# A change to a kernel

A Trainium2 kernel in Tile. Each change is traced through the code before it is run; then its result is given, and at the end why.

## The inputs

From the reference program:

~~~python
D_MODEL = 1024
BATCH = 1
SEQ = 1024
DEPTH = 1
DEC_BATCH = 8
DEC_SEQ = 4
PAST_LEN = 8192
PAGE_SIZE = 128
MIX_WIDTH = D_MODEL
A_WIDTH = MIX_WIDTH // 2
B_WIDTH = MIX_WIDTH - A_WIDTH
A_HEAD_DIM = 128
A_KEY_DIM = 128
A_HEADS = A_WIDTH // A_HEAD_DIM
A_QK = A_HEADS * A_KEY_DIM
CONV_WIDTH = 31
CHUNK = 64
EPS = 1e-6
IN_WIDTH = A_QK + A_QK + A_WIDTH + A_WIDTH + 2 * B_WIDTH + B_WIDTH
kernel_name = "hymba_hgrn2_conformer_conv_step"
_drawn_inputs = setup_inputs
def setup_inputs(seed: int = 0) -> dict:
    key = jax.random.key(seed)
    ks = jax.random.split(key, 16)
    f32 = jnp.float32
    return {
        "x_prompt": jax.random.normal(ks[0], (BATCH, SEQ, D_MODEL), f32),
        "x_sample": jax.random.normal(ks[1], (DEC_BATCH, DEC_SEQ, D_MODEL), f32),
        "state_hgrn": 0.5 * jax.random.normal(ks[2], (DEPTH, DEC_BATCH, A_HEADS, A_KEY_DIM, A_HEAD_DIM), f32),
        "state_conv": 0.5 * jax.random.normal(ks[3], (DEPTH, DEC_BATCH, CONV_WIDTH - 1, B_WIDTH), f32),
        "norm_in_g": 1.0 + 0.05 * jax.random.normal(ks[4], (DEPTH, D_MODEL), f32),
        "w_in": jax.random.normal(ks[5], (DEPTH, D_MODEL, IN_WIDTH), f32) * D_MODEL ** -0.5,
        "lb_logits": 0.5 * jax.random.normal(ks[6], (DEPTH + 1, A_QK), f32),
        "hgrn_norm_g": 1.0 + 0.05 * jax.random.normal(ks[7], (DEPTH, A_HEAD_DIM), f32),
        "b_glu": 0.02 * jax.random.normal(ks[8], (DEPTH, 2 * B_WIDTH), f32),
        "conv_w": jax.random.normal(ks[9], (DEPTH, CONV_WIDTH, B_WIDTH), f32) * CONV_WIDTH ** -0.5,
        "conv_b": 0.02 * jax.random.normal(ks[10], (DEPTH, B_WIDTH), f32),
        "ln_g": 1.0 + 0.05 * jax.random.normal(ks[11], (DEPTH, B_WIDTH), f32),
        "ln_b": 0.02 * jax.random.normal(ks[12], (DEPTH, B_WIDTH), f32),
        "w_out": jax.random.normal(ks[13], (DEPTH, MIX_WIDTH, D_MODEL), f32) * MIX_WIDTH ** -0.5,
        "final_norm_g": 1.0 + 0.05 * jax.random.normal(ks[14], (D_MODEL,), f32),
    }
def setup_inputs(seed=0):
    import zlib
    import numpy as np
    out = dict(_drawn_inputs(seed))
    spreads = {}
    factors = {'hgrn_norm_g': 2.821, 'b_glu': 2.808, 'conv_b': 5.86, 'ln_g': 4.094, 'ln_b': 8.0}
    for name, (base, spread) in spreads.items():
        noise = np.random.default_rng([zlib.crc32(name.encode()), seed]).standard_normal(out[name].shape)
        drawn = base * np.exp(spread * noise) if base else spread * noise
        out[name] = __import__('jax').numpy.asarray(drawn.astype(out[name].dtype))
    for name, factor in factors.items():
        out[name] = (out[name] * factor).astype(out[name].dtype)
    return out
~~~

## The kernel

This version passes the check below. Parts that the changes do not touch are left out, as marked.

~~~python
import math
from contextlib import ExitStack
from functools import partial
import concourse.bass as bass
import concourse.tile as tile
from concourse import mybir
from concourse.masks import make_identity
F32 = mybir.dt.float32
BF16 = mybir.dt.bfloat16
F32R = mybir.dt.float32r
U8 = mybir.dt.uint8
I32 = mybir.dt.int32
AF = mybir.ActivationFunctionType
ALU = mybir.AluOpType
AX = mybir.AxisListType
P = 128
D = 1024
SEQ = 1024
NB = 8
NS = 4
ST = NB * NS
TOK = SEQ + ST
MB = 352
KO = 8
H = 4
CW = 31
PAD = CW - 1
UW = PAD + SEQ
UEND = UW + NB * (PAD + NS)
EPS = 1e-6
LB_MIN = 0.02
VPOS = 4
LEAD = 10.0
HU = 3
NWARM = 12
X1 = 2
LHP = 2000
HP = 3000
BQ, BF, BI, BZA, BGA, BGB, BZB = 0, 4, 8, 12, 16, 20, 24
C_HG = 0
C_BGLU = 1
C_CW = 9
C_CB = C_CW + 4 * CW
C_LNG = C_CB + 4
C_LNB = C_LNG + 4
C_LOG = C_LNB + 4
C_END = C_LOG + 8
LEVELS = (64, 32, 16, 8, 4, 2, 1)
NMASK = 2 + len(LEVELS)
class Clock:
    def __init__(self, eng, cost):
        self.eng, self.cost, self.ns = eng, cost, 0.0
    def __getattr__(self, name):
        f = getattr(self.eng, name)
        def g(*a, **k):
            self.ns += self.cost(name, a, k)
            return f(*a, **k)
        return g
def _free(ap):
    n = 1
    for d in ap.shape[1:]:
        n *= d
    return n
def _dve_ns(name, a, k):
    n = _free(a[0])
    return 90 + n / 0.96 * (2 if "scan" in name else 1)
def _pe_ns(name, a, k):
    rhs = k.get("rhs")
    n = _free(a[0])
    if rhs is None:
        return 109
    return max(107, n / 2.4) if rhs.dtype == F32R else max(60, 4 * n / 2.4)
def emit(nc, tc, h, fast, flag_out=None):
    HW = 6 if fast else 5
    with ExitStack() as ctx:
        pool = ctx.enter_context(tc.tile_pool(name="sb%d" % fast, bufs=1))
        psp = ctx.enter_context(
            tc.tile_pool(name="ps%d" % fast, bufs=1, space=bass.MemoryType.PSUM)
        )
        def sb(shape, tag, bufs=1, dt=F32):
            return pool.tile(shape, dt, tag=tag, name=tag, bufs=bufs)
        def big(dt=F32, w=TOK):
            return pool.tile([P, 4, w], dt, tag="big", name="big", bufs=6)
        def bank(tag, bufs):
            return psp.tile([P, 512], F32, tag=tag, name=tag, bufs=bufs)
        def mmbank():
            return bank("mm", 4)
        def aux():
            return bank("aux", 2)
        S = nc.scalar
        V, T = Clock(nc.vector, _dve_ns), Clock(nc.tensor, _pe_ns)
        ident = sb([P, P], "ident")
        make_identity(nc, ident)
        eps = sb([P, 1], "eps")
        nc.vector.memset(eps, EPS)
        avgr = sb([P, P], "avg", dt=F32R)
        avg = avgr.bitcast(F32)
        av = sb([P, P], "st", 5)
        nc.vector.memset(av, 1.0 / P)
        nc.vector.tensor_copy(avgr, av)
        xT = [[big(F32R) for _ in range(2)] for _ in range(2)]
        wih = big(F32R, D).rearrange("p a (b n) -> p (a b) n", n=512)
        wil = []
        gin = sb([P, D], "u", 2)
        vt = sb([P, 8, 512], "vt")
        vs = sb([P, P], "vs")
        xsT = sb([P, KO, ST], "ho", 2)
        X = {"raw": 1, "u": 2, "wh": 2, "qkg": 5}
        XTAG = ("raw", "u", "wh", "wh", "raw", "qkg", "u", "wh", "qkg")
        def load_x(tb):
            n = P if tb < 8 else ST
            xr = sb([P, D], XTAG[tb], X[XTAG[tb]])
            src = h["xp"][tb * P : (tb + 1) * P, :] if tb < 8 else h["xs"]
            nc.sync.dma_start(xr[0:n, :], src)
            return xr, n
        def prep_x(tb, xr, n):
            sq = sb([P, 1], "ss", 4)
            junk = sb([P, D], "hw", HW, BF16)
            S.activation(junk[0:n, :], xr[0:n, :], AF.Square, accum_out=sq[0:n, :])
            S.activation(sq[0:n, :], sq[0:n, :], AF.Ln, bias=eps[0:n, :], scale=1.0 / D)
            S.activation(sq[0:n, :], sq[0:n, :], AF.Exp, scale=-0.5)
            V.scalar_tensor_tensor(
                xr[0:n, :], xr[0:n, :], sq[0:n, :], gin[0:n, :], ALU.mult, ALU.mult
            )
            for hf in range(2):
                tp = aux() if hf else mmbank()
                for k in range(4):
                    ko = hf * 4 + k
                    T.transpose(
                        tp[:, k * n : (k + 1) * n],
                        xr[0:n, ko * P : (ko + 1) * P],
                        ident[0:n, 0:n],
                    )
                src = tp[:, 0 : 4 * n].rearrange("p (k t) -> p k t", t=n)
                hi = xT[0][hf][:, :, tb * P : tb * P + n]
                S.copy(hi, src)
                if tb == 8:
                    S.copy(xsT[:, 4 * hf : 4 * hf + 4, :], src)
                V.tensor_tensor(
                    xT[1][hf][:, :, tb * P : tb * P + n], src, hi.bitcast(F32), ALU.subtract
                )
        def v_block(tb):
            ps = bank(("ops", "ptps")[tb % 2], 1)
            i = 0
            for ko in range(KO):
                for a, b in ((0, 0), (0, 1), (1, 0)):
                    T.matmul(
                        ps,
                        lhsT=xT[a][ko // 4][:, ko % 4, tb * P : (tb + 1) * P],
                        rhs=wih[:, ko, :] if b == 0 else wil[ko // 2][:, ko % 2, :],
                        start=(i == 0),
                        stop=(i == 23),
                    )
                    i += 1
            S.copy(vt[:, tb, :], ps)
        def col_tiles(ps, n, first, last, lhsT, w):
            for j in range(4):
                T.matmul(
                    ps[j * ST : (j + 1) * ST, 0:n],
                    lhsT=lhsT,
                    rhs=w(j),
                    start=first,
                    stop=last,
                    tile_position=(0, j * ST),
                )
        S.preload_act_table_set("natural_log_exp_and_others")
        warm = mmbank()
        for _ in range(NWARM):
            T.matmul(warm[:, 0:P], lhsT=avg, rhs=avg, start=True, stop=True)
        xs = {0: load_x(0)}
        nc.sync.dma_start(gin, h["gin"].partition_broadcast(P))
        wrs = []
        for j in range(4):
            wr = sb([P, 2, 512], "wraw" if j < 2 else "wl", 2)
            nc.sync.dma_start(wr, h["wi"][:, 2 * j : 2 * j + 2, :])
            wrs.append(wr)
            if j == X1:
                xs[1] = load_x(1)
        xs[8] = load_x(8)
        prep_x(0, *xs[0])
        for j in range(4):
            dst = wih[:, 2 * j : 2 * j + 2, :]
            S.copy(dst, wrs[j])
            wil.append(sb([P, 2, 512], "qkg", 5, F32R))
            V.tensor_tensor(wil[j], wrs[j], dst.bitcast(F32), ALU.subtract)
            if j == X1:
                prep_x(1, *xs[1])
        prep_x(8, *xs[8])
        vps = mmbank()
        for j in range(4):
            for k in range(2):
# ... lines 192 to 201 left out
        for tb in range(2, 8):
# ... lines 203 to 222 left out
        nc.gpsimd.memset(rsts, 1.0)
        nc.gpsimd.memset(rsts.rearrange("p (c t) -> p c t", t=NS)[:, :, 0:1], 0.0)
        pts = [sb([P, 2, P], "pt%d" % i) for i in range(2)]
        for t in pts:
            nc.gpsimd.memset(t, 0.0)
        qzs = [sb([P, NB * (ST + NS)], "qz%d" % i) for i in range(1)]
        for t in qzs:
            nc.gpsimd.memset(t, 0.0)
        bones = sb([P, P], "bones")
        nc.sync.dma_start(bones, h["bones"])
        ptss = sb([P, ST], "pts")
        nc.gpsimd.memset(ptss, 0.0)
# ... lines 235 to 239 left out
        lt = sb([P, 12], "lt")
        V.tensor_tensor(lt[:, 0:4], l0, l1, ALU.max)
        V.tensor_tensor(lt[:, 4:8], l0, lt[:, 0:4], ALU.subtract)
        V.tensor_tensor(lt[:, 8:12], l1, lt[:, 0:4], ALU.subtract)
# ... lines 244 to 251 left out
        wv4 = cols[:, C_CW : C_CW + 4 * CW].rearrange("p (c j) -> p c j", j=CW)
        V.tensor_tensor(
            wsum.rearrange("p (c j) -> p c j", j=15), wv4[:, :, 0:30:2], wv4[:, :, 1:30:2], ALU.add
        )
        V.tensor_tensor(
            cb2, cols[:, C_CB : C_CB + 4], cols[:, C_CB : C_CB + 4], ALU.add
        )
        def load_w(blk):
            with tc.high_priority(HP):
                wr = sb([P, KO, P], "wraw", 2)
                nc.sync.dma_start(wr, h["win"][blk])
                hi = sb([P, KO, P], "wh", 2, F32R)
                lo = sb([P, KO, P], "wl", 2, F32R)
                S.copy(hi, wr)
                V.tensor_tensor(lo, wr, hi.bitcast(F32), ALU.subtract)
            return hi, lo
        def after(ins, prev):
            tc.add_manual_dep(
                getattr(ins, "ins", ins),
                getattr(prev, "ins", prev).name,
                mybir.DependencyInfo(mybir.DependencyClass.NoSync, mybir.DependencyReason.DATA),
                reason="activation table sets in batches",
            )
        def lnexp_after(prev):
            after(S.preload_act_table_set("natural_log_exp_and_others"), prev)
        bg = []
        hq = []
        hdone = set()
        def step(q):
            while q:
                try:
                    next(q[0])
                    return
                except StopIteration:
                    q.pop(0)
        def drain(n=1):
            for _ in range(n):
                step(bg)
        def pump():
            for _ in range(HU):
                step(hq)
            while bg and V.ns < T.ns + LEAD * 1000:
                step(bg)
        def project(w, evac, ndrain, nbs=(2, 0, 1), more=()):
            pss = []
            for nb in range(3):
                ps = mmbank()
                i = 0
                for ko in range(KO):
                    for a, b in ((0, 0), (0, 1), (1, 0)):
                        T.matmul(
                            ps[:, 0:MB],
                            lhsT=w[b][:, ko, :],
                            rhs=xT[a][ko // 4][:, ko % 4, nb * MB : (nb + 1) * MB],
                            start=(i == 0),
                            stop=(i == 23),
                        )
                        i += 1
                pss.append(ps)
                if nb < 2 and ndrain:
                    pump()
            with tc.high_priority(HP):
                last = None
                for nb in nbs:
                    for ins in evac(nb, pss[nb][:, 0:MB]):
                        if last is not None:
                            after(ins, last)
                        last = ins
                for f in more:
                    ins = f()
                    after(ins, last)
                    last = ins
                if last is not None:
                    lnexp_after(last)
            if ndrain:
                pump()
        def act_into(dst, func, bias=0.0):
            def f(nb, ps):
                return [S.activation(dst[:, nb * MB : (nb + 1) * MB], ps, func, bias=bias)]
            return f
        cv = big()
        late = {}
        def hgrn(hd, q, k, g):
            vcols = slice(hd * P, (hd + 1) * P)
            rows = slice(hd * ST, (hd + 1) * ST)
            ptps = late["ptps"]
            st = None
            for hf in range(2):
                c0 = hf * 512
                gv = g[:, c0 : c0 + 512]
                qv = q[:, c0 : c0 + 512]
                kv = k[:, c0 : c0 + 512]
                def hw():
                    return sb([P, 512], "hw", HW)
                def rel(blk, idx, src=gv, n=512, mk=hw):
                    d = mk()
                    v = src.rearrange("p (c t) -> p c t", t=blk)
                    V.tensor_tensor(
                        d.rearrange("p (c t) -> p c t", t=blk),
                        v,
                        v[:, :, idx : idx + 1].to_broadcast([P, n // blk, blk]),
                        ALU.subtract,
                    )
                    return d
                def level(hs, src=gv, n=512, mk=hw, qq=qv, kk=kv):
                    blk = 2 * hs
                    d = rel(blk, hs - 1, src, n, mk)
                    d3 = d.rearrange("p (c t) -> p c t", t=blk)
                    q3 = qq.rearrange("p (c t) -> p c t", t=blk)
                    k3 = kk.rearrange("p (c t) -> p c t", t=blk)
                    l, r = slice(0, hs), slice(hs, blk)
                    S.activation(d3[:, :, l], d3[:, :, l], AF.Exp, scale=-1.0)
                    S.activation(d3[:, :, r], d3[:, :, r], AF.Exp)
                    V.tensor_tensor(d3[:, :, l], d3[:, :, l], k3[:, :, l], ALU.mult)
                    V.tensor_tensor(d3[:, :, r], d3[:, :, r], q3[:, :, r], ALU.mult)
                    return d
                def base(blk, idx, src=gv, n=512, mk=hw, qq=qv, kk=kv):
                    d = rel(blk, idx, src, n, mk)
                    kb = mk()
                    S.activation(kb, d, AF.Exp, scale=-1.0)
                    S.activation(d, d, AF.Exp)
                    V.tensor_tensor(kb, kb, kk, ALU.mult)
                    V.tensor_tensor(d, d, qq, ALU.mult)
                    return d, kb
                def masked(dst, src, m):
                    V.copy_predicated(dst, m, src)
                eg = sb([P, 4], "eg", 2)
                S.activation(eg, gv.rearrange("p (c t) -> p c t", t=P)[:, :, P - 1], AF.Exp)
                ki = hw()
                for c in range(4):
                    S.activation(
                        ki[:, c * P : (c + 1) * P],
                        gv[:, c * P : (c + 1) * P],
                        AF.Exp,
                        bias=gv[:, (c + 1) * P - 1 : (c + 1) * P],
                        scale=-1.0,
                    )
# ... lines 389 to 392 left out
                kT = sb([P, 512], "ho", 2)
# ... lines 394 to 503 left out
            def sm():
                return sb([P, ST], "sm", 8)
# ... lines 506 to 612 left out
            lo = sb([P, 512], "ho", 2, F32R)
            hi = sb([P, 512], "ho", 2, F32R)
# ... lines 615 to 626 left out
        def conv(c, u):
            y = cv[:, c, 0:SEQ]
            def tap(j):
                return cols[:, C_CW + c * CW + j : C_CW + c * CW + j + 1]
            us = u[:, UW:UEND].rearrange("p (b t) -> p b t", t=PAD + NS)
            wv = cols[:, C_CW + c * CW : C_CW + (c + 1) * CW]
            ys = cv[:, c, SEQ:TOK].rearrange("p (b t) -> p t b", t=NS)
            for t2 in range(0, NS, 2):
                pr = sb([P, 2, NB, CW], "cq", 2)
                for t in range(2):
                    V.tensor_tensor(
                        pr[:, t],
                        us[:, :, t2 + t : t2 + t + CW],
                        wv.unsqueeze(1).to_broadcast([P, NB, CW]),
                        ALU.mult,
                    )
                V.tensor_reduce(ys[:, t2 : t2 + 2], pr, axis=AX.X, op=ALU.add)
            V.tensor_scalar(
                cv[:, c, SEQ:TOK], cv[:, c, SEQ:TOK], cols[:, C_CB + c : C_CB + c + 1], None, ALU.add
            )
            yield
# ... lines 648 to 653 left out
            cb = cols[:, C_CB + c : C_CB + c + 1]
            S.activation(q0, uo[:, 15:527], AF.Identity, bias=cb, scale=tap(30))
            S.activation(q1, ue[:, 15:527], AF.Copy, scale=tap(29))
            yield
            for i in range(14, -1, -1):
                lo = 15 - i
                for acc, src, w in (
                    (q0[:, lo:], uo[:, 15 : 527 - lo], tap(2 * i)),
                    (q1[:, lo - 1 :], ue[:, 15 : 527 - lo + 1], tap(2 * i + 1)),
                ):
                    if i == 14 and acc.shape[-1] == 512:
                        continue
                    V.scalar_tensor_tensor(acc, src, w, acc, ALU.mult, ALU.add)
                    yield
            V.tensor_tensor(sm, ue[:, 15:527], sm, ALU.add)
            S.activation(r, sm, AF.Identity, bias=cb2[:, c : c + 1], scale=tap(30))
            V.tensor_tensor(r, r, q0, ALU.subtract)
            yield
            V.tensor_tensor(r[:, 1:], r[:, 1:], q1[:, 0:511], ALU.subtract)
            V.tensor_tensor(q0, q0, q1, ALU.add)
            yield
            for i in range(14, -1, -1):
                lo = 15 - i
                w2 = wsum[:, c * 15 + i : c * 15 + i + 1]
                V.scalar_tensor_tensor(
                    r[:, lo:], sm[:, 0 : 512 - lo], w2, r[:, lo:], ALU.mult, ALU.add
                )
                yield
        def glu_evac(u, func, bias):
            us = u[:, UW:UEND].rearrange("p (b t) -> p b t", t=PAD + NS)
            def f(nb, ps):
                n = min(MB, SEQ - nb * MB)
                parts = [(u[:, PAD + nb * MB : PAD + nb * MB + n], ps[:, 0:n])]
                if n < MB:
                    parts.append((us[:, :, PAD:], ps[:, n:MB].rearrange("p (b t) -> p b t", t=NS)))
                out = []
                for dst, src in parts:
                    if func is not None:
                        out.append(S.activation(dst, src, func, bias=bias))
                    else:
                        V.scalar_tensor_tensor(dst, src, bias, dst, ALU.add, ALU.mult)
                return out
            return f
        order = []
        ORD = "gb0 ga0 gb1 ga1 f0 q0 f1 q1 gb2 ga2 f2 q2 gb3 ga3 f3 q3"
        order = [(t[:-1], int(t[-1])) for t in ORD.split()]
        order += [("za", c) for c in range(4)] + [("zb", c) for c in range(4)]
        base_of = {"gb": BGB, "ga": BGA, "f": BF, "q": BQ, "za": BZA, "zb": BZB}
        ws = [load_w(base_of[order[0][0]] + order[0][1])]
        cur = {}
        def silu_tile():
            return sb([P, TOK], "qkg", 5)
        ln_state = {"done": []}
        def mean(ps, hi, lo):
            T.matmul(ps, lhsT=avgr, rhs=hi, start=True, stop=False)
            T.matmul(ps, lhsT=avgr, rhs=lo, start=False, stop=True)
        def ln_pre():
            s = sb([P, TOK], "qkg", 5)
            V.tensor_tensor(s, cv[:, 0, :], cv[:, 1, :], ALU.add)
            V.tensor_tensor(s, s, cv[:, 2, :], ALU.add)
            ln_state["s"] = s
        zb = []
        def ln_main():
            s = ln_state["s"]
            for nb in range(3):
                cs = slice(nb * MB, (nb + 1) * MB)
                with tc.high_priority(LHP):
                    V.tensor_tensor(s[:, cs], s[:, cs], cv[:, 3, cs], ALU.add)
                    mp = bank("ptps", 1)
                    hi, lo = (sb([P, MB], "cq", 2, F32R) for _ in range(2))
                    S.activation(hi, s[:, cs], AF.Copy, scale=0.25)
                    V.scalar_tensor_tensor(
                        lo, s[:, cs], 0.25, hi.bitcast(F32), ALU.mult, ALU.subtract
                    )
                    mean(mp[:, 0:MB], hi, lo)
                    V.tensor_tensor(
                        cv[:, :, cs],
                        cv[:, :, cs],
                        mp[:, 0:MB].unsqueeze(1).to_broadcast([P, 4, MB]),
                        ALU.subtract,
                    )
                    sq = sb([P, 4, MB], "u", 2)
                    S.activation(sq, cv[:, :, cs], AF.Square, scale=0.5)
                    V.tensor_tensor(sq[:, 0:2], sq[:, 0:2], sq[:, 2:4], ALU.add)
                    V.tensor_tensor(sq[:, 0], sq[:, 0], sq[:, 1], ALU.add)
                    vp = aux()
                    hi, lo = (sb([P, MB], "cq", 2, F32R) for _ in range(2))
                    S.copy(hi, sq[:, 0])
                    V.tensor_tensor(lo, sq[:, 0], hi.bitcast(F32), ALU.subtract)
                    mean(vp[:, 0:MB], hi, lo)
                    r = sq[:, 1]
                    S.activation(r, vp[:, 0:MB], AF.Ln, bias=eps)
                    S.activation(r, r, AF.Exp, scale=-0.5)
                    V.tensor_tensor(
                        cv[:, :, cs],
                        cv[:, :, cs],
                        r.unsqueeze(1).to_broadcast([P, 4, MB]),
                        ALU.mult,
                    )
                ln_state["done"].append(nb)
                yield
        def ln_silu(c, nb):
            cs = slice(nb * MB, (nb + 1) * MB)
            return S.activation(
                cv[:, c, cs],
                cv[:, c, cs],
                AF.Silu,
                bias=cols[:, C_LNB + c : C_LNB + c + 1],
                scale=cols[:, C_LNG + c : C_LNG + c + 1],
            )
        def ln_gate(nb, cs=range(4)):
            ts = slice(nb * MB, (nb + 1) * MB)
            for c in cs:
                V.tensor_tensor(cv[:, c, ts], cv[:, c, ts], zb[c][:, ts], ALU.mult)
        for i, (kind, c) in enumerate(order):
            if i == VPOS:
                t0 = T.ns
                for tb in range(8):
                    v_block(tb)
                T.ns = t0
                ptps = bank("ptps", 1)
                V.memset(ptps, 0.0)
                late["ptps"] = ptps
                mixa = late["mixa"] = big()
            if i + 1 < len(order):
                ws.append(load_w(base_of[order[i + 1][0]] + order[i + 1][1]))
            w = ws.pop(0)
            nd = 1
            if kind == "gb":
                u = sb([P, 4 * MB], "u", 2)
                nc.gpsimd.memset(u[:, 0:PAD], 0.0)
                nc.sync.dma_start(
                    u[:, UW:UEND].rearrange("p (b t) -> p b t", t=PAD + NS)[:, :, 0:PAD], h["sc"][c]
                )
                cur["u"] = u
                project(
                    w, glu_evac(u, AF.Sigmoid, cols[:, C_BGLU + 4 + c : C_BGLU + 5 + c]), nd
                )
            elif kind == "ga":
                u = cur["u"]
                project(w, glu_evac(u, None, cols[:, C_BGLU + c : C_BGLU + c + 1]), nd)
                nc.sync.dma_start(h["o_cp"][c], u[:, SEQ:UW])
                nc.sync.dma_start(
                    h["o_cs"][c],
                    u[:, UW:UEND].rearrange("p (b t) -> p b t", t=PAD + NS)[:, :, NS:],
                )
                bg.append(conv(c, u))
                if c == 3:
                    def lnp():
                        ln_pre()
                        yield
                    bg.insert(len(bg) - 1, lnp())
                    bg.append(ln_main())
            elif kind == "f":
                kt = sb([P, TOK], "qkg", 5)
                g = sb([P, TOK], "qkg", 5)
                project(w, act_into(kt, AF.Sigmoid), nd)
                S.activation(g, kt, AF.Ln, bias=lb[:, c : c + 1], scale=omlb[:, c : c + 1])
                S.activation(
                    kt, kt, AF.Identity, bias=omlb[:, c : c + 1], scale=nomlb[:, c : c + 1]
                )
                for hf in range(4):
                    gs = g[:, hf * 256 : hf * 256 + 256]
                    V.tensor_tensor_scan(gs, rst, gs, 0.0, ALU.mult, ALU.add)
                gs = g[:, SEQ:TOK]
                V.tensor_tensor_scan(gs, rsts, gs, 0.0, ALU.mult, ALU.add)
                cur["kt"], cur["g"] = kt, g
            elif kind == "q":
                q = sb([P, TOK], "qkg", 5)
                project(w, act_into(q, AF.Silu), nd)
                hq.append(hgrn(c, q, cur["kt"], cur["g"]))
            elif kind == "za":
                z = silu_tile()
                project(w, act_into(z, AF.Silu), nd)
                while c not in hdone:
                    step(hq)
                V.tensor_tensor(mixa[:, c, :], mixa[:, c, :], z, ALU.mult)
            else:
                z = silu_tile()
                zb.append(z)
                if c == 2:
                    while not ln_state["done"]:
                        step(bg)
                    n0 = len(ln_state["done"])
                    project(
                        w,
                        act_into(z, AF.Silu),
                        nd,
                        more=[partial(ln_silu, j, nb) for nb in range(n0) for j in range(4)],
                    )
                    for nb in range(n0):
                        ln_gate(nb, range(3))
                elif c == 3:
                    drain(1000)
                    project(
                        w,
                        act_into(z, AF.Silu),
                        0,
                        (0, 1, 2),
                        more=[partial(ln_silu, j, nb) for nb in range(n0, 3) for j in range(4)],
                    )
                    for nb in range(3):
                        ln_gate(nb, range(3, 4) if nb < n0 else range(4))
                else:
                    project(w, act_into(z, AF.Silu), nd)
            if kind == "ga" and c == 0:
                V.ns = T.ns
        if flag_out is not None:
            lmin = sb([P, 1], "lmin")
            V.tensor_reduce(lmin, lb, axis=AX.X, op=ALU.min)
            fp = aux()
            T.matmul(fp[0:1, 0:P], lhsT=lmin, rhs=ident, start=True, stop=True)
            fm = sb([1, 1], "fm")
            V.tensor_reduce(fm, fp[0:1, 0:P], axis=AX.X, op=ALU.min)
            V.tensor_scalar(flag_out, fm, LB_MIN, None, ALU.is_lt)
        wo = []
        hi0 = pool.tile([P, 4, D], F32R, tag="vt", name="vt", bufs=1)
        hi1 = lo1 = None
        for ko in range(KO):
            tag, bufs = ("raw", 1) if ko % 3 == 2 else ("wraw", 2)
            wr = sb([P, D], tag, bufs)
            nc.sync.dma_start(wr, h["wo"][:, ko, :])
            if ko < 4:
                hi = hi0[:, ko, :]
                los = [
                    sb([P, 512], *(("hw", HW) if ko < 3 else ("cq", 2)), F32R)
                    for _ in range(2 if fast or ko != 2 else 1)
                ]
                if len(los) < 2:
                    los.append(sb([P, 512], "qkg", 5, F32R))
            else:
                if ko == 4:
                    hi1 = big(F32R, D)
                    lo1 = big(F32R, D)
                hi = hi1[:, ko - 4, :]
                los = [lo1[:, ko - 4, 0:512], lo1[:, ko - 4, 512:D]]
            S.copy(hi, wr)
            if ko < 4:
                for j in range(2):
                    js = slice(512 * j, 512 * j + 512)
                    V.tensor_tensor(los[j], wr[:, js], hi[:, js].bitcast(F32), ALU.subtract)
            else:
                V.tensor_tensor(lo1[:, ko - 4, :], wr, hi.bitcast(F32), ALU.subtract)
            wo.append((hi, los))
        gfin = sb([P, D], "qkg", 5)
        nc.sync.dma_start(gfin, h["gfin"].partition_broadcast(P))
        def newton(y, v):
            V.scalar_tensor_tensor(v, y, y, v, ALU.mult, ALU.mult)
            V.tensor_scalar(v, v, -0.5, 1.5, ALU.mult, ALU.add)
            V.tensor_tensor(y, y, v, ALU.mult)
        def sample_out():
            ops_s = bank("ops", 1)
            for ko in range(KO):
                hi, los = wo[ko]
                m = (mixa if ko < 4 else cv)[:, ko % 4, SEQ:TOK]
                parts = (
                    lambda q: hi.bitcast(F32)[:, q * 256 : (q + 1) * 256],
                    lambda q: los[q // 2].bitcast(F32)[:, q % 2 * 256 : q % 2 * 256 + 256],
                )
                for i, w in enumerate(parts):
                    col_tiles(ops_s, 256, ko == 0 and i == 0, ko == KO - 1 and i == 1, m, w)
            ys = sb([P, 256], "ho", 2)
            nc.sync.dma_start(ys, h["xs4"])
            gs = sb([P, 256], "rst")
            nc.sync.dma_start(gs, h["gfin4"])
            V.tensor_tensor(ys, ops_s[:, 0:256], ys, ALU.add)
            sq = sb([P, 1], "ss", 4)
            junk = sb([P, 512], "ho", 2)
            S.activation(junk[:, 0:256], ys, AF.Square, accum_out=sq)
            sp = aux()
            T.matmul(sp[:, 0:1], lhsT=bones, rhs=sq, start=True, stop=True)
            sq = sb([P, 1], "ss", 4)
            v0 = sb([P, 1], "ss", 4)
# ... lines 927 to 931 left out
            nc.sync.dma_start(h["o_ys"], ys)
        def split_mix(tb):
            ts = slice(tb * P, (tb + 1) * P)
            hi = sb([P, KO, P], "wh", 2, F32R)
            lo = sb([P, KO, P], "wl", 2, F32R)
            for gi, m in enumerate((mixa, cv)):
                hv = hi[:, 4 * gi : 4 * gi + 4, :]
                S.copy(hv, m[:, :, ts])
                V.tensor_tensor(
                    lo[:, 4 * gi : 4 * gi + 4, :], m[:, :, ts], hv.bitcast(F32), ALU.subtract
                )
            return hi, lo
        def out_mm(ps, mix, half, ko):
            hi, lo = mix
            whi, wlo = wo[ko]
            for j, (a, w) in enumerate(
                ((hi, whi[:, half * 512 : half * 512 + 512]), (hi, wlo[half]),
                 (lo, whi[:, half * 512 : half * 512 + 512]))
            ):
                T.matmul(
                    ps,
                    lhsT=a[:, ko, :],
                    rhs=w,
                    start=(ko == 0 and j == 0),
                    stop=(ko == KO - 1 and j == 2),
                )
        xres = {}
        def finish(tb, pss):
            if tb % 4 == 0:
                xres["t"] = big(w=D)
                nc.sync.dma_start(
                    xres["t"], h["xp"][tb * P : (tb + 4) * P, :].rearrange("(b p) d -> p b d", p=P)
                )
            xr = xres["t"][:, tb % 4, :]
            y = sb([P, D], "qkg", 5)
            sqs = sb([P, 2], "ss2", 4)
            sq = sb([P, 1], "ss", 4)
            v0 = sb([P, 1], "ss", 4)
            for half in range(2):
                hs = slice(half * 512, half * 512 + 512)
                V.tensor_tensor(y[:, hs], pss[half], xr[:, hs], ALU.add)
                S.activation(xr[:, hs], y[:, hs], AF.Square, accum_out=sqs[:, half : half + 1])
                V.tensor_tensor(y[:, hs], y[:, hs], gfin[:, hs], ALU.mult)
                if half == 0:
                    V.tensor_scalar(v0, sqs[:, 0:1], 1.0 / D, EPS, ALU.mult, ALU.add)
            S.activation(sq, sqs[:, 1:2], AF.Ln, bias=v0, scale=1.0 / D)
            S.activation(sq, sq, AF.Exp, scale=-0.5)
            V.scalar_tensor_tensor(v0, sqs[:, 1:2], 1.0 / D, v0, ALU.mult, ALU.add)
            newton(sq, v0)
            for half in range(2):
                hs = slice(half * 512, half * 512 + 512)
                if half == 0:
                    S.activation(y[:, hs], y[:, hs], AF.Copy, scale=sq)
                else:
                    V.tensor_scalar(y[:, hs], y[:, hs], sq, None, ALU.mult)
                nc.sync.dma_start(h["o_yp"][tb * P : (tb + 1) * P, hs], y[:, hs])
        mixes = [split_mix(0), split_mix(1)]
        pss = [[mmbank(), mmbank()] for _ in range(2)]
        for kos in (range(4), range(4, KO)):
            for tb in range(2):
                for half in range(2):
                    for ko in kos:
                        out_mm(pss[tb][half], mixes[tb], half, ko)
        for tb in range(2):
            finish(tb, pss[tb])
        sample_out()
        for tb in range(2, 8):
            mix = split_mix(tb)
            ps = [mmbank(), mmbank()]
            for half in range(2):
                for ko in range(KO):
                    out_mm(ps[half], mix, half, ko)
            finish(tb, ps)
def program(nc, tc, h, fallback=True):
    with tc.tile_pool(name="flag", bufs=1) as fp:
        flag = fp.tile([1, 1], I32, name="flag")
        emit(nc, tc, h, True, flag)
        if fallback:
            slow = nc.values_load(flag[0:1, 0:1], min_val=0, max_val=1)
            with tc.If(slow > 0):
                emit(nc, tc, h, False)
def _layout(i):
# ... lines 1014 to 1016 left out
    def colv(v, n):
        return np.asarray(v).reshape(n, P).T
    def pk(m):
        return m.reshape(KO, P, -1).transpose(1, 0, 2)
    t = np.arange(P)
    masks = [t[:, None] <= t[None, :]]
    for hs in LEVELS:
        same = (t[:, None] // (2 * hs)) == (t[None, :] // (2 * hs))
        masks.append(same & (t[:, None] % (2 * hs) < hs) & (t[None, :] % (2 * hs) >= hs))
    masks.append(t[:, None] == t[None, :])
    masks = np.stack(masks, 1).astype(np.int32)
    smask = masks[:ST, :, :ST].copy()
    blk = (t[:ST, None] // NS) == (t[None, :ST] // NS)
    smask[:, 0, :] &= blk.astype(np.int32)
    smask = np.tile(smask, (4, 1, 1))
    bmask = ((t[:, None] % ST // NS) == np.arange(NB)[None, :]).astype(np.float32)
    bones = (t[:, None] % ST == t[None, :] % ST).astype(np.float32)
    xs = np.asarray(i["x_sample"]).reshape(ST, D)
    gfin = np.asarray(i["final_norm_g"]).reshape(D)
# ... lines 1036 to 1065 left out
_OUT = {
# ... lines 1067 to 1073 left out
def kernel(**inputs):
# ... lines 1075 to 1080 left out
    for name, a in arrays.items():
        h[name] = nc.dram_tensor(
            name, a.shape, mybir.dt.from_np(a.dtype), kind="ExternalInput"
        ).ap()
    for name, shape in _OUT.items():
        h[name] = nc.dram_tensor(name, shape, F32, kind="ExternalOutput").ap()
# ... lines 1087 to 1099 left out
~~~

## The check

Each version is built for the chip and then run in the instruction-level simulator with its race detector on. The run must end, and the outputs must be finite and agree with the reference within bounds. A version can fail by a data race, a semaphore race, a deadlock, NaN or inf, wrong values, a read of memory that it has not written, or a refusal by the build. The simulator fills memory that was never written with NaN and refuses most reads of bytes that still belong to an earlier tile. Tile gives a tile its slot at its first write; tiles of one tag take their slots in the order in which the code first writes them, while other ready work may be reordered; a deadlock over slots is found when the kernel is built.

## Change 1, to the kernel above

~~~diff
--- before.py
+++ after.py
@@ -21,6 +21,7 @@
 ST = NB * NS
 TOK = SEQ + ST
 MB = 352
+TB = 512
 KO = 8
 H = 4
 CW = 31
@@ -69,7 +70,7 @@
     n = _free(a[0])
     if rhs is None:
         return 109
-    return max(107, n / 2.4) if rhs.dtype == F32R else max(60, 4 * n / 2.4)
+    return max(107, n / 2.4 + 13) if rhs.dtype == F32R else max(60, 4 * n / 2.4 + 10)
 def emit(nc, tc, h, fast, flag_out=None):
     HW = 6 if fast else 5
     with ExitStack() as ctx:
@@ -79,12 +80,14 @@
         )
         def sb(shape, tag, bufs=1, dt=F32):
             return pool.tile(shape, dt, tag=tag, name=tag, bufs=bufs)
-        def big(dt=F32, w=TOK):
-            return pool.tile([P, 4, w], dt, tag="big", name="big", bufs=6)
+        def big(dt=F32, w=TOK, tag="big"):
+            return pool.tile([P, 4, w], dt, tag=tag, name=tag, bufs={"big": 2, "xt": 4}[tag])
         def bank(tag, bufs):
             return psp.tile([P, 512], F32, tag=tag, name=tag, bufs=bufs)
         def mmbank():
-            return bank("mm", 4)
+            return bank("mm", 3)
+        def smpbank():
+            return bank("smp", 1)
         def aux():
             return bank("aux", 2)
         S = nc.scalar
@@ -98,13 +101,16 @@
         av = sb([P, P], "st", 5)
         nc.vector.memset(av, 1.0 / P)
         nc.vector.tensor_copy(avgr, av)
-        xT = [[big(F32R) for _ in range(2)] for _ in range(2)]
+        xT = [
+            [big(F32R, SEQ, "xt") for _ in range(2)]
+            for _ in range(2)
+        ]
         wih = big(F32R, D).rearrange("p a (b n) -> p (a b) n", n=512)
         wil = []
         gin = sb([P, D], "u", 2)
         vt = sb([P, 8, 512], "vt")
         vs = sb([P, P], "vs")
-        xsT = sb([P, KO, ST], "ho", 2)
+        xsT = sb([P, KO, ST], "xsT")
         X = {"raw": 1, "u": 2, "wh": 2, "qkg": 5}
         XTAG = ("raw", "u", "wh", "wh", "raw", "qkg", "u", "wh", "qkg")
         def load_x(tb):
@@ -132,10 +138,11 @@
                         ident[0:n, 0:n],
                     )
                 src = tp[:, 0 : 4 * n].rearrange("p (k t) -> p k t", t=n)
+                if tb == 8:
+                    S.copy(xsT[:, 4 * hf : 4 * hf + 4, :], src)
+                    continue
                 hi = xT[0][hf][:, :, tb * P : tb * P + n]
                 S.copy(hi, src)
-                if tb == 8:
-                    S.copy(xsT[:, 4 * hf : 4 * hf + 4, :], src)
                 V.tensor_tensor(
                     xT[1][hf][:, :, tb * P : tb * P + n], src, hi.bitcast(F32), ALU.subtract
                 )
@@ -264,7 +271,7 @@
                 lo = sb([P, KO, P], "wl", 2, F32R)
                 S.copy(hi, wr)
                 V.tensor_tensor(lo, wr, hi.bitcast(F32), ALU.subtract)
-            return hi, lo
+            return hi, lo, wr
         def after(ins, prev):
             tc.add_manual_dep(
                 getattr(ins, "ins", ins),
@@ -278,7 +285,7 @@
         hq = []
         hdone = set()
         def step(q):
-            while q:
+            while q and not (q[0] is late.get("ln") and len(hdone) < H):
                 try:
                     next(q[0])
                     return
@@ -291,29 +298,52 @@
             for _ in range(HU):
                 step(hq)
             while bg and V.ns < T.ns + LEAD * 1000:
+                if bg[0] is late.get("ln") and len(hdone) < H:
+                    break
                 step(bg)
-        def project(w, evac, ndrain, nbs=(2, 0, 1), more=()):
+        def project(w, evac, ndrain, more=()):
             pss = []
-            for nb in range(3):
+            smp = smpbank()
+            for nb in range(2):
                 ps = mmbank()
                 i = 0
                 for ko in range(KO):
                     for a, b in ((0, 0), (0, 1), (1, 0)):
                         T.matmul(
-                            ps[:, 0:MB],
+                            ps,
                             lhsT=w[b][:, ko, :],
-                            rhs=xT[a][ko // 4][:, ko % 4, nb * MB : (nb + 1) * MB],
+                            rhs=xT[a][ko // 4][:, ko % 4, nb * TB : (nb + 1) * TB],
                             start=(i == 0),
                             stop=(i == 23),
                         )
                         i += 1
+                    if nb == 1 and ko == 3:
+                        T.matmul(
+                            smp[:, P : P + ST], lhsT=sps, rhs=bones[:, 0:ST], start=True, stop=True
+                        )
+                        if ndrain:
+                            pump()
                 pss.append(ps)
-                if nb < 2 and ndrain:
-                    pump()
+                if nb == 0:
+                    for ko in range(KO):
+                        j = ko % 4
+                        T.matmul(
+                            smp[j * ST : (j + 1) * ST, 0:P],
+                            lhsT=xsT[:, ko, :],
+                            rhs=w[2][:, ko, :],
+                            start=(ko < 4),
+                            stop=(ko >= 4),
+                            tile_position=(0, j * ST),
+                        )
+                    sps = sb([P, P], "sps", 2)
+                    S.copy(sps, smp[:, 0:P])
+                    if ndrain:
+                        pump()
+            pss.append(smp[:, P : P + ST])
             with tc.high_priority(HP):
                 last = None
-                for nb in nbs:
-                    for ins in evac(nb, pss[nb][:, 0:MB]):
+                for nb in range(3):
+                    for ins in evac(nb, pss[nb]):
                         if last is not None:
                             after(ins, last)
                         last = ins
@@ -327,7 +357,9 @@
                 pump()
         def act_into(dst, func, bias=0.0):
             def f(nb, ps):
-                return [S.activation(dst[:, nb * MB : (nb + 1) * MB], ps, func, bias=bias)]
+                return [
+                    S.activation(dst[:, nb * TB : min(TOK, (nb + 1) * TB)], ps, func, bias=bias)
+                ]
             return f
         cv = big()
         late = {}
@@ -682,10 +714,10 @@
         def glu_evac(u, func, bias):
             us = u[:, UW:UEND].rearrange("p (b t) -> p b t", t=PAD + NS)
             def f(nb, ps):
-                n = min(MB, SEQ - nb * MB)
-                parts = [(u[:, PAD + nb * MB : PAD + nb * MB + n], ps[:, 0:n])]
-                if n < MB:
-                    parts.append((us[:, :, PAD:], ps[:, n:MB].rearrange("p (b t) -> p b t", t=NS)))
+                if nb < 2:
+                    parts = [(u[:, PAD + nb * TB : PAD + (nb + 1) * TB], ps)]
+                else:
+                    parts = [(us[:, :, PAD:], ps.rearrange("p (b t) -> p b t", t=NS))]
                 out = []
                 for dst, src in parts:
                     if func is not None:
@@ -803,7 +835,8 @@
                         ln_pre()
                         yield
                     bg.insert(len(bg) - 1, lnp())
-                    bg.append(ln_main())
+                    late["ln"] = ln_main()
+                    bg.append(late["ln"])
             elif kind == "f":
                 kt = sb([P, TOK], "qkg", 5)
                 g = sb([P, TOK], "qkg", 5)
@@ -849,7 +882,6 @@
                         w,
                         act_into(z, AF.Silu),
                         0,
-                        (0, 1, 2),
                         more=[partial(ln_silu, j, nb) for nb in range(n0, 3) for j in range(4)],
                     )
                     for nb in range(3):
@@ -883,8 +915,8 @@
                     los.append(sb([P, 512], "qkg", 5, F32R))
             else:
                 if ko == 4:
-                    hi1 = big(F32R, D)
-                    lo1 = big(F32R, D)
+                    hi1 = big(F32R, D, "xt")
+                    lo1 = big(F32R, D, "xt")
                 hi = hi1[:, ko - 4, :]
                 los = [lo1[:, ko - 4, 0:512], lo1[:, ko - 4, 512:D]]
             S.copy(hi, wr)
@@ -958,7 +990,7 @@
         xres = {}
         def finish(tb, pss):
             if tb % 4 == 0:
-                xres["t"] = big(w=D)
+                xres["t"] = big(w=D, tag="xt")
                 nc.sync.dma_start(
                     xres["t"], h["xp"][tb * P : (tb + 4) * P, :].rearrange("(b p) d -> p b d", p=P)
                 )
@@ -986,7 +1018,7 @@
                     V.tensor_scalar(y[:, hs], y[:, hs], sq, None, ALU.mult)
                 nc.sync.dma_start(h["o_yp"][tb * P : (tb + 1) * P, hs], y[:, hs])
         mixes = [split_mix(0), split_mix(1)]
-        pss = [[mmbank(), mmbank()] for _ in range(2)]
+        pss = [[mmbank(), mmbank()], [mmbank(), smpbank()]]
         for kos in (range(4), range(4, KO)):
             for tb in range(2):
                 for half in range(2):
~~~

### Trace

1. The diff, hunk by hunk.
- `TB = 512`: new token block width.
- `_pe_ns`: cost estimates; moves only where `pump` stops.
- `big` gets a tag: "big" 2 slots, "xt" 4. PSUM "mm" 4 to 3; new "smp" 1.
- `xT`: four [P,4,1024] tiles on "xt". `xsT` leaves "ho" for its own tag.
- `prep_x`: tb 8 writes only `xsT`.
- `load_w` also returns `wr` (tag "wraw", 2 slots).
- `step`, `pump`: `ln_main` is held back until `len(hdone) == H`.
- `project`: two 512-wide blocks on "mm"; sample tokens through `smp`, new `sps`, and `bones`.
- `act_into`, `glu_evac`: new slices.
- `late["ln"]` set; `nbs` argument dropped.
- `hi1`, `lo1`, `xres["t"]` move to "xt"; `pss[1][1]` uses "smp".

2. PSUM and SBUF totals. Banks: mm 3, smp 1, aux 2, ops 1, ptps 1 make 8, the same as 4+2+1+1 before. SBUF per partition: before 6 × 4·1056·4 = 101376 B. After: "big" 2 × 16896 = 33792, "xt" 4 × 16384 = 65536, `xsT` 1024, `sps` 2 × 512 = 1024, sum 101376 B. "ho" stays sized by its [P,512] tiles. The printed total is unchanged.

3. Can "big" live on 2 slots? Users: `wih`, `cv`, `mixa`. Before, four `xT` plus these three shared 6, so these three already had two. `wih` is last read in `v_block(7)` at `i == VPOS`, and `mixa = big()` follows it. `mixa` takes the slot of `wih`, `cv` holds the other.

4. Can "xt" live on 4? `xT` is last read in the final `project` (zb3). Then `hi1`, `lo1` take two slots, `xres` at tb 0 a third, at tb 4 the fourth. Four slots, four tiles, none waiting on a later instruction. Lines 192 to 222 (`vps`, the tb loop) are left out; `xsT` existed for the sample rows, and no printed line reads `xT` past column 1024.

5. Sample matmuls. ko 0..3: j = 0..3, `start=True`, output `smp[32j:32j+32, 0:128]`; ko 4..7 return to the same j with `stop=True`. `lhsT=xsT[:, ko, :]` is [128,32] fp32, `rhs=w[2][:, ko, :]` [128,128] fp32; the column tile `j*ST` equals the output's start partition. Does the start of j = 1 clear the bits of j = 0? The Trainium skill, "PSUM — Partial Sum Buffer", states that a first matmul clears the bank only on the quadrants it writes, and that groups in different quadrants are independent. Quadrant j ends with x·W over k-chunks j and j+4. `xsT` is written for all 8 ko by `prep_x(8)` before any `project`.

6. The fold. `S.copy(sps, smp[:, 0:P])` reads all 128 partitions, all written in step 5. The fold gives out[f,t] = Σp sps[p,f]·bones[p,t], with `bones = t[:, None] % ST == t[None, :] % ST`; column t < 32 selects p = t, t+32, t+64, t+96, the four partials. Output [128 features, 32 tokens] at columns 128..159. Its `start=True` clears bits on all quadrants, but those groups are finished and copied, which its read of `sps` forces. `sps` is bound at nb 0 and used at nb 1, ko 3. The open group in `ps` sits in another bank, so its bits survive. `bones` is loaded by `nc.sync.dma_start(bones, h["bones"])` earlier in the code.

7. Is `smp` read by ScalarE while TensorE writes it? Copy, fold, evacuation are chained by data inside one tile, which Tile orders per bank. The next `project`'s `smp` takes the single slot only after this evacuation releases it. That evacuation is traced before the next project's matmuls and needs nothing from them.

8. Evacuation slices. `act_into`: nb 0 gives 0:512, nb 1 512:1024, nb 2 1024:1056, width 32 against the [128,32] source. `glu_evac`: nb 0 `u[:, 30:542]`, nb 1 `u[:, 542:1054]`, ending at UW = 1054; nb 2 `us[:, :, 30:]` is [P,8,4] against `ps` split with t = 4. Every column formerly covered is still covered.

9. `wr` now lives until the sample matmuls. Trip i: `load_w(i+1)` is traced, then `project(i)` reads wr_i; two live, two slots. Trip i+1: `load_w(i+2)` needs the slot of wr_i, whose last reader was traced in trip i. Its wait on the sync queue points backward only. First loads: `wrs[0]`, `wrs[1]` are released by their copy, their subtract and the `vps` matmuls, all traced before the first `load_w`. Last trip (i = 23) loads nothing; the `wo` loads wait for wr_22 and wr_23. No cycle.

10. "mm" with 3 slots. A project holds two; `pump` runs inside it. The bodies of `hgrn` and `head_norm` are partly left out; before, three were held at the second `pump` with one spare, and now two with one spare. At the end `mm, mm, mm, smp` are live together: exactly 3 + 1. For tb 2..7 each pair waits on `finish` of earlier blocks, already traced. `warm` has no reader and is released after its matmuls.

11. The guard in `step`. Can it spin in Python? `pump` breaks when the head is `ln`. `while not ln_state["done"]: step(bg)` runs at zb2, after each za trip ran `while c not in hdone: step(hq)`, so all four are done and the guard is open; `drain(1000)` likewise. Before `late["ln"]` exists, `q[0] is None` is false. `step(hq)` never has `ln` at its head. The guard keeps `mp = bank("ptps", 1)` behind the last `hgrn`, the holder of the single "ptps" slot, so that slot is not requested early.

12. Pump timing. Three pumps per project, as before: after nb 0, mid nb 1, end. Mid-group work touches other banks. TensorE estimate per project drops from 72 × 147 = 10.6 µs to about 48 × 226 + 8 × 223 + 63 = 12.7 µs; correction: it rises, so `bg` advances faster. `lnp` is inserted before conv(3) and takes a "qkg" slot when reached, after conv(2). Live "qkg" tiles near f3, q3: kt, g, q of heads 2 and 3 plus `s`. Head 2 receives three `hq` steps per pump over the same pump count as before, and `lnp` is not queued before ga3. The conv and hgrn step counts are left out, so this cannot be counted.

13. Precision. Sample tokens now use plain fp32 operands, the form `col_tiles` uses in `sample_out`, in place of the three-term split; the sum of four partials is fp32 in PSUM.

14. Weighing. No printed line gives a certain fault: banks total 8, SBUF is unchanged, slots of "big", "xt", "wraw", "mm" close, and the sample path computes the right sums. The riskiest new access is the fold into `smp[:, P : P + ST]` sharing a bank with the partials, closed by `S.copy(sps, smp[:, 0:P])` feeding it. The remaining exposure is a slot deadlock from shifted pump timing. The version should pass.

Verdict before the run: it passes the check (chance of passing: 73 in 100).

### Result

The version passed the check. It also gave the right result on a Trainium2 chip.

## Why change 1 passed

A near version deadlocked:

~~~text
DeadlockException: Deadlock detected!
Tile wh_4136 (needed by I-4138, InstTensorCopy from kernel.py::971) is waiting for a slot of tag 'wh' (without tag= or offset=, a tile's tag is its name) of pool 'sb1' (bufs=2); all of that tag's slots are held by wh_3895, wh_3901.
Tile big_3877 (needed by I-3879, InstTensorCopy from kernel.py::922) is waiting for a slot of tag 'big' (without tag= or offset=, a tile's tag is its name) of pool 'sb1' (bufs=2); all of that tag's slots are held by big_395, big_969.
[cut]
~~~

From that version to this one:

~~~diff
--- before.py
+++ after.py
@@ -916,6 +916,6 @@
             else:
                 if ko == 4:
-                    hi1 = big(F32R, D)
-                    lo1 = big(F32R, D)
+                    hi1 = big(F32R, D, "xt")
+                    lo1 = big(F32R, D, "xt")
                 hi = hi1[:, ko - 4, :]
                 los = [lo1[:, ko - 4, 0:512], lo1[:, ko - 4, 512:D]]
@@ -991,5 +991,5 @@
         def finish(tb, pss):
             if tb % 4 == 0:
-                xres["t"] = big(w=D)
+                xres["t"] = big(w=D, tag="xt")
                 nc.sync.dma_start(
                     xres["t"], h["xp"][tb * P : (tb + 4) * P, :].rearrange("(b p) d -> p b d", p=P)
~~~

The weakest place is the cut of tag "big" from six slots to two: `bufs={"big": 2, "xt": 4}[tag]`. The deciding rule comes from the check and the code: a tile needs a free slot of its tag at its first write, and a slot frees only after the holder's last access, read or write.

`cv` and `mixa` hold both "big" slots to the end, because `split_mix` reads them for tb 0 to 7 and `sample_out` reads them too. Any further "big" tile therefore waits for those readers.

In the near version `hi1 = big(F32R, D)` stayed on "big". The message shows `big_3877` waiting behind `big_395` and `big_969`, at line 922, `S.copy(hi, wr)`, which is the first write of `hi1`; the two holders are `cv` and `mixa`. It also shows `wh_4136` waiting behind `wh_3895` and `wh_3901`, at line 971, `S.copy(hv, m[:, :, ts])`: the `hi` of `split_mix(2)` behind those of `split_mix(0)` and `split_mix(1)`. Those two are released only after `out_mm` for ko 4 to 7, which needs `hi1`. `mixa` and `cv` are released only after `split_mix(7)`. That closes the cycle at build time, so no program reaches a chip.

Here `hi1`, `lo1` and both `xres["t"]` tiles use "xt": four tiles on four slots, freed once the last `project` has read `xT`. The original kernel was protected the same way, by the four `xT` slots among its six.

The trace in hindsight. Steps 3 and 4 decided it: `wih`, `cv`, `mixa` on two "big" slots, four late tiles on four "xt" slots.

False steps:
- Step 10, "before, three were held at the second `pump` with one spare": the old second `pump` ran after nb 1, with two of the four "mm" banks held and two spare, so the change cuts the spare from two to one.
- Step 12 says the TensorE estimate "drops"; it rises from 10.6 µs to 12.7 µs, as the step itself then corrects.

Steps 4, 9, 10, 11 and 12 rested in part on left-out lines (192 to 222, `hgrn`, `conv`). The run settles the "mm" 3-slot doubt and the "qkg" pump-timing doubt; the chip run confirms the `smp` fold. The `tc.If(slow > 0)` branch is likely not run.

To carry over. When a change splits a pool tag or lowers its `bufs`, list every allocation on each resulting tag to the end of the kernel. Check that no late tile waits on a slot whose holder is still read by work that depends on that late tile.
